# A change to a kernel

A Trainium2 kernel in raw Bass. Each change is traced through the code before it is run; then its result is given, and at the end why.

## The inputs

From the reference program:

~~~python
D_MODEL = 1024
BATCH = 1
SEQ = 256
DEPTH = 1
N_META = 16
BLOCK = 128
D_FF = 2816
EPS = 1e-6
NEG_INF = -1e30
MLA_HEADS = 8
MLA_Q_RANK = 256
MLA_KV_RANK = 128
MLA_NOPE_DIM = 64
MLA_ROPE_DIM = 32
MLA_QK_DIM = MLA_NOPE_DIM + MLA_ROPE_DIM
MLA_V_DIM = 64
ROPE_THETA = 10000.0
FOX_HEADS = 8
FOX_HEAD_DIM = 64
D_MIX = MLA_HEADS * MLA_V_DIM + FOX_HEADS * FOX_HEAD_DIM
IN_SPLITS = (MLA_Q_RANK, MLA_KV_RANK, MLA_ROPE_DIM, 3 * FOX_HEADS * FOX_HEAD_DIM, FOX_HEADS)
D_IN = sum(IN_SPLITS)
HG_HEADS = 8
HG_DK = 128
HG_DV = D_MODEL // HG_HEADS
HG_KW = HG_HEADS * HG_DK
HG_VW = HG_HEADS * HG_DV
HG_CHUNK = 32
CONV_WIDTH = D_MODEL
CONV_K = 31
IN_SIZES = (HG_KW, HG_KW, HG_VW, HG_VW, CONV_WIDTH, CONV_WIDTH, D_MODEL, D_MODEL)
IN_SPLITS_2 = tuple(int(s) for s in np.cumsum(IN_SIZES)[:-1])
N_IN = sum(IN_SIZES)
PEER_HEADS = 8
PEER_NKEYS = 128
PEER_EXPERTS = PEER_NKEYS * PEER_NKEYS
PEER_DQ = 256
PEER_TOPK = 16
PEER_BLOCK = 128
_drawn_inputs = setup_inputs
def setup_inputs(seed=0):
    out = dict(first_inputs(seed))
    for name, value in second_inputs(seed + 1).items():
        if name != "x":
            out[name + "_2"] = value
    return out
def setup_inputs(seed=0):
    import zlib
    import numpy as np
    out = dict(_drawn_inputs(seed))
    spreads = {}
    factors = {'g_ffn1': 5.328,
     'g_mix': 5.182,
     'g_cq': 8.0,
     'g_ckv': 8.0,
     'g_q_mla': 8.0,
     'g_k_mla': 8.0,
     'g_q_fox': 8.0,
     'g_k_fox': 8.0,
     'g_ffn2': 6.301,
     'ada_b_2': 3.912,
     'norm1_g_2': 8.0,
     'hg_norm_g_2': 45.881,
     'conv_b_2': 64.0,
     'conv_ln_g_2': 64.0,
     'conv_ln_b_2': 64.0,
     'norm2_g_2': 59.456,
     'final_g_2': 7.932}
    for name, (base, spread) in spreads.items():
        noise = np.random.default_rng([zlib.crc32(name.encode()), seed]).standard_normal(out[name].shape)
        drawn = base * np.exp(spread * noise) if base else spread * noise
        out[name] = jnp.asarray(drawn.astype(out[name].dtype))
    for name, factor in factors.items():
        out[name] = (out[name] * factor).astype(out[name].dtype)
    return out
~~~

## The kernel

This version passes the check below. Parts that the changes do not touch are left out, as marked.

~~~python
from contextlib import ExitStack
import numpy as np
import concourse.bass as bass
from concourse import mybir
F32 = mybir.dt.float32
F32R = mybir.dt.float32r
U32 = mybir.dt.uint32
ACT = mybir.ActivationFunctionType
ALU = mybir.AluOpType
AX_X = mybir.AxisListType.X
P = 128
D = 1024
KT = D // P
SEQ = 256
N_META = 16
T = N_META + SEQ
X0 = N_META
TT = SEQ // P
D_FF = 2816
FT = D_FF // P
EPS = 1e-6
HEADS = 8
QK = 96
NOPE = 64
ROPE = 32
HD = 64
# ... lines 27 to 32 left out
RING = 4
# ... lines 34 to 36 left out
ADA_Q = 4
# ... lines 38 to 61 left out
BASE = {}
_at = 0
for _name, _n in PARTS:
    BASE[_name] = _at
# ... lines 66 to 75 left out
N_COLS = _at
# ... lines 77 to 88 left out
        at = CON[name][0]
# ... lines 90 to 106 left out
    for at in (NOPE, NOPE + half):
# ... lines 108 to 123 left out
def runs(base, n, peel=0):
    at, out = base, []
# ... lines 126 to 134 left out
def each_piece(eng, base, n, body, peel=0):
    for at, turns in runs(base, n, peel):
# ... lines 137 to 142 left out
def program(nc, a, out):
    ctx = ExitStack()
    with ctx:
        def sb(name, shape, dt=F32):
            return ctx.enter_context(nc.sbuf_tensor(name, shape, dt))
        def sem(name):
            return ctx.enter_context(nc.semaphore(name))
        pairs = nc.dram_tensor("pairs", (NKEYS * NKEYS, 2 * D), F32, kind="Internal").ap()
        ps = ctx.enter_context(nc.psum_tensor("ps", [P, 8, 512], F32))
# ... lines 152 to 155 left out
        cols = sb("cols", [P, N_COLS])
        con = sb("con", [P, N_CONSTS])
        masks = sb("masks", [P, (len(LEVELS) - 1) * P], U32)
        rstd = sb("rstd", [P, T])
# ... lines 160 to 164 left out
        eps = sb("eps", [P, 1])
        warm = sb("warm", [P, 1])[:, :]
# ... lines 167 to 170 left out
        def place(at=None):
            if at is not None:
                spot[0] = at
        def view(*shape):
            n = int(np.prod(shape))
            assert spot[0] + n <= ARENA, (spot[0], n)
            v = arena[:, spot[0]:spot[0] + n]
            spot[0] += n
            names = "abcd"[:len(shape)]
            if len(shape) == 1:
                return v
            return v.rearrange(f"p ({' '.join(names)}) -> p {' '.join(names)}",
                               **dict(zip(names, shape)))
# ... lines 184 to 187 left out
        def C(name):
            at, n = CON[name]
            return con[:, at:at + n]
        def V(name, k=0, n=1):
            return cols[:, COL[name] + k:COL[name] + k + n]
# ... lines 193 to 198 left out
        split = spot[0]
        w_hi, w_hi_f = parts("w_hi", 4, HALF)
        w_lo, _ = parts("w_lo", 4, HALF)
        u_hi, u_hi_f = parts("u_hi", KT, T)
        u_lo, _ = parts("u_lo", KT, T)
        parts_end = spot[0]
        glu_lo, _ = parts("glu_lo", FT, T)
        act_g = view(RING, T)
        act_end = spot[0]
        place(phase)
        sq = view(KT, T)
        praw = view(12, T)
        assert spot[0] <= split, "the second feed-forward's first weights are split while the heads' outputs are used"
        lat_sq = act_g
# ... lines 213 to 218 left out
        ckvn = view(T)
        cumz = view(T)
# ... lines 221 to 226 stand in the diff
        fk = view(HEADS // 2, T)
        vM = view(3, HEADS * HD)
        vF = view(3, HEADS * HD)
# ... lines 230 to 310 left out
        part_u = sb("part_u", [P, 2, TT, TOPK], U32)
        eidx = sb("eidx", [P, HEADS * TT * TOPK], U32)
# ... lines 313 to 318 stand in the diff
        small_in = sem("small_in")
        final_in = sem("final_in")
# ... lines 321 to 324 left out
        set_up = sem("set_up")
# ... lines 326 to 328 left out
        sq_done = sem("sq_done")
        ss_done = sem("ss_done")
        sqrt_done = sem("sqrt_done")
        rstd_done = sem("rstd_done")
        u_scaled = sem("u_scaled")
        u_done = sem("u_done")
        hi_done = sem("hi_done")
        lo_done = sem("lo_done")
        half_used = sem("half_used")
        u_hi_done = sem("u_hi_done")
        u_lo_done = sem("u_lo_done")
        glu_made = sem("glu_made")
        glu_high = sem("glu_high")
        keys_in = sem("keys_in")
        silu_done = sem("silu_done")
        glu_done = sem("glu_done")
        down_done = sem("down_done")
        h_done = sem("h_done")
        proj_ev = sem("proj_ev")
        fv_ev = sem("fv_ev")
        lat_mm = sem("lat_mm")
        lat_sqrt = sem("lat_sqrt")
# ... lines 351 to 442 left out
        gain_mm = sem("gain_mm")
        out_done = sem("out_done")
# ... lines 445 to 451 stand in the diff
        GATES = [ACT.Silu, ACT.Sigmoid, ACT.Sigmoid]
# ... lines 453 to 455 left out
        LEVEL_BANKS = [2, 0]
# ... lines 457 to 459 left out
        def half_number(part, piece, e):
            return (piece - GAPS[part]) * 2 + e
# ... lines 462 to 465 left out
        NORM_COLS = [slice(0, T), slice(0, T), xc, xc, xc]
# ... lines 467 to 486 left out
        def _(sp):
            sp.dma_start(h[:, :, :], a["x_t"]).then_inc(x_in, 16)
            def load(piece, slot):
                sp.wait_ge(used, piece - (RING - 1))
                src = a["stream"][piece] if isinstance(piece, int) else \
                    a["stream"][bass.ds(piece, 1)].rearrange("o p m -> p (o m)")
                sp.dma_start(ring[:, slot, :], src).then_inc(landed[slot], 16)
            def load_ada(kt, q):
                sp.wait_ge(ada_step, kt * ADA_Q + (q + 3))
                n = kt * ADA_Q + q
                src = a["ada"][n] if isinstance(n, int) else a["ada"][bass.ds(n, 1)].rearrange("o p w -> p (o w)")
                sp.dma_start(ada_ring[:, q % 2, :], src).then_inc(ada_in[q % 2], 16)
            def pair_up(block):
                first = block * P if isinstance(block, int) else bass.ds(block * P, P)
# ... lines 501 to 516 left out
            first = RING + KT // 2 * 2 * RING
# ... lines 518 to 545 left out
        def _(pool):
            pool.memset(eps[:, :], EPS).then_inc(set_up, 1)
            for q in range(ADA_Q):
                pool.memset(ada_acc[:, q, :], 0.0).then_inc(ada_step, 1)
            def low(k, piece, slot, e):
                half = slot % 2 * 2 + e
                pool.wait_ge(hi_done, half_number(k, piece, e + 1))
                if e:
                    pool.wait_ge(lo_done, piece + (1 - GAPS[k]))
                    if isinstance(piece, int) and piece in (BASE["ffn2"], BASE["w_b"]):
                        pool.wait_ge(used, piece)
                _, lo, hi = w_parts(k)
                pool.tensor_tensor(lo[:, half, :], ring[:, slot, e * HALF:(e + 1) * HALF], hi[:, half, :], ALU.subtract
                                   ).then_inc(used if e else lo_done, 1)
# ... lines 560 to 564 left out
            pool.wait_ge(h_done, 3 * KT)
# ... lines 566 to 573 left out
            for n in range(ROWS):
# ... lines 575 to 581 left out
                elif SLOT_AT[n] >= ARENA_SLOTS:
                    pool.wait_ge(q_mm, q_pieces(RING_HEADS[SLOT_AT[n] - ARENA_SLOTS]))
                pool.indirect_dma_start(slot_of(n), None, pairs, bass.IndirectOffsetOnAxis(ap=eidx[:, n:n + 1], axis=0)
# ... lines 585 to 592 stand in the diff
                    act.wait_ge(landed[slot], turn * 16 + 16)
                if not isinstance(n, int) or n >= 4:
                    act.wait_ge(half_used, n - 3)
                half = slot % 2 * 2 + e
                act.activation(w_parts(k)[0][:, half, :], ring[:, slot, e * HALF:(e + 1) * HALF], ACT.Copy).then_inc(hi_done, 1)
            def high2(k, piece, slot, turn):
                for e in range(2):
                    high(k, piece + 2, (slot + 2) % RING, turn + (slot + 2) // RING, e)
# ... lines 601 to 621 stand in the diff
                act.wait_ge(ss_done, n + 1)
                act.activation(rstd[:, 0:w], ps[:, 0, 0:w], ACT.Sqrt, bias=eps[:, :]).then_inc(sqrt_done, 1)
            def ffn(k):
# ... lines 625 to 633 stand in the diff
                t = n % TT
                act.wait_ge(pT_mm, n + 1)
# ... lines 636 to 639 left out
                act.activation(probsT[:, n % 2, 0:full, :],
                               ps[:, bank, 0:full * P].rearrange("p (a b) -> p a b", b=P), ACT.Copy)
                act.activation(probsT[0:N_META, n % 2, full, :], ps[0:N_META, bank, full * P:full * P + P], ACT.Copy
                               ).then_inc(pT_ev, 1)
            def head_out(n):
                hd, t = divmod(n, TT)
                half = HD * (hd % 2)
# ... lines 647 to 683 stand in the diff
                           ).then_inc(fstat_sqrt, 1)
            for b in range(4):
                act.wait_ge(q_raw_mm, b + 1)
                src = ps[0:QK, HEAD_BANKS[b], :].rearrange("p (a t) -> p a t", a=2)
                act.activation(qm[0:QK, 2 * b:2 * b + 2, :], src, ACT.Copy, scale=V("g_q")[0:QK])
                act.activation(qsq[0:QK, 2 * b:2 * b + 2, :], src, ACT.Square).then_inc(q_raw_ev, 1)
            for hd in range(HEADS):
                act.wait_ge(k_raw_mm, hd + 1)
                src = ps[0:NOPE, HEAD_BANKS[hd % 4], 0:T]
                act.activation(km[0:NOPE, hd, :], src, ACT.Copy, scale=V("g_k")[0:NOPE])
                act.activation(ksq[0:NOPE, hd, :], src, ACT.Square).then_inc(k_raw_ev, 1)
            act.wait_ge(mstat_mm, 1)
            act.activation(mrms[:, 0:32], ps[:, 6, 0:32], ACT.Sqrt, bias=eps[:, :]).then_inc(mstat_sqrt, 1)
# ... lines 697 to 699 left out
            for t in range(3):
                n = P if t < 2 else N_META
                act.activation(vM[0:n, t, :], ps[0:n, t, :], ACT.Copy).then_inc(vm_ev, 1)
            fr = slice(FL_ROW, FL_ROW + HEADS)
            act.wait_ge(z_done, 3)
            act.activation(logf[fr, 1, :], logf[fr, 1, :], ACT.Exp, scale=-1.0).then_inc(f_exp, 1)
            act.wait_ge(f_exp, 1)
            act.activation(logf[fr, 2, :], logf[fr, 1, :], ACT.Ln, bias=1.0).then_inc(f_ln, 1)
            units = 2 * HEADS * TT
            for n in range(units):
# ... lines 710 to 714 left out
                act.activation(probs[:, n % 4, 0:keys_n], ps[:, n % 3, 0:keys_n], ACT.Exp,
                               bias=nmx[:, n:n + 1], scale=q_scale(hd, t),
# ... lines 717 to 721 left out
            probs_out(units - 2)
            head_out(units - 3)
# ... lines 724 to 734 stand in the diff
            for r in (1, 2):
                act.activation(lb[:, r], lb[:, r], ACT.Exp).then_inc(lb_e, 1)
            act.dma_start(keys, a["keys"]).then_inc(keys_in, 16)
            u_high(3)
            def z_copy(to, fn, piece, slot, turn):
                for e in range(2):
                    act.wait_ge(half_used, half_number(1, piece, e + 1))
# ... lines 742 to 768 left out
            act.activation(key, pre, ACT.Identity, scale=-1.0, bias=1.0).then_inc(f_done, 1)
            act.wait_ge(half_used, half_number(1, BASE["z_gate"] - 1, 2))
# ... lines 771 to 778 left out
            act.activation(sq2[:, :, :], z[:, 0], ACT.Square).then_inc(ln_act, 1)
# ... lines 780 to 782 left out
            act.activation(rstd[:, 0:SEQ], ps[:, LN_BANK, 0:SEQ], ACT.Sqrt, bias=eps[:, :]).then_inc(ln_act, 1)
# ... lines 784 to 790 left out
            act.activation(cv_hi[:, :, :], z[:, 0], ACT.Copy).then_inc(cv_hi_done, 1)
# ... lines 792 to 799 left out
            for b in range(4):
                act.wait_ge(oh_mm, b + 1)
                flat = slice(2 * b, 2 * b + 2)
                act.activation(o_h[:, flat, :].rearrange("p h t -> p (h t)"), ps[:, b, :], ACT.Copy).then_inc(oh_ev, 1)
                act.activation(sq2[:, flat, :].rearrange("p h t -> p (h t)"), ps[:, b, :], ACT.Square).then_inc(oh_ev, 1)
# ... lines 805 to 807 left out
            act.activation(o_rms, ps[:, 0, 0:2 * HEADS], ACT.Sqrt, bias=eps[:, :]).then_inc(on_act, 1)
# ... lines 809 to 815 left out
            for m in range(KT):
                late(12 + m)
                act.wait_ge(merged, m + 1)
                act.activation(m_hi[:, m, :], gates[:, 1, m, :], ACT.Copy).then_inc(m_hi_done, 1)
            norm(4, before=[lambda n=n: late(n) for n in range(20, 24)])
            def tok_copy(n):
                act.wait_ge(tok_mm, n + 1)
                act.activation(hf[:, n // 2, n % 2 * 512:n % 2 * 512 + 512], ps[:, 6 + n % 2, :], ACT.Copy).then_inc(tok_ev, 1)
# ... lines 824 to 826 left out
            def first_head(t):
                c = slice(t * P, (t + 1) * P)
                for e in range(2):
                    act.wait_ge(q_mm, t * 2 + e + 1)
                    act.activation(qh[:, 0, e, c], ps[:, e, c], ACT.Copy).then_inc(q_ev, 1)
# ... lines 832 to 836 left out
            def half_head(hd, e):
# ... lines 838 to 840 left out
                act.activation(qh[:, hd % 2, e, :], ps[:, q_bank(hd) + e, 0:SEQ], ACT.Copy).then_inc(q_ev, 1)
# ... lines 842 to 853 left out
            def mean_root(t):
                act.wait_ge(fin_step, FINAL_STEPS * t + 3)
                act.activation(fin[:, 2 * t + 1:2 * t + 2], fin[:, 2 * t:2 * t + 1], ACT.Sqrt, bias=eps[:, :],
                               scale=1.0 / D).then_inc(fin_act, 1)
            for g, group in enumerate(GROUPS):
# ... lines 859 to 863 left out
                for n in range(group.start, group.stop):
# ... lines 865 to 867 left out
                    act.activation(diag[:, n % DIAGS, :], ident, ACT.Copy, scale=wts[:, w:w + 1]).then_inc(diag_made, 1)
# ... lines 869 to 874 left out
                if g == GAIN_AFTER + 1:
                    act.wait_ge(gain_mm, 1)
                    for half in range(2):
                        act.activation(y_gain[:, half * 512:half * 512 + 512], ps[:, 6 + half, :], ACT.Copy).then_inc(tok_ev, 1)
# ... lines 879 to 882 left out
        def _(dve):
            steps = {}
            def then(ins, s):
                steps[s.name] = steps.get(s.name, 0) + 1
                ins.then_inc(s, 1)
                dve.wait_ge(s, steps[s.name])
            dve.wait_ge(cols_in, 16)
# ... lines 890 to 896 stand in the diff
                    dve.wait_ge(u_hi_done, KT * n + k + 1)
                    dve.tensor_tensor(u_lo[:, k, 0:w], u[:, k, 0:w], u_hi_f[:, k, 0:w], ALU.subtract).then_inc(u_lo_done, 1)
                def shifted(k):
                    dve.wait_ge(u_scaled, KT * (n - 3) + k + 1)
                    dve.tensor_scalar(u[:, k, 0:w], u[:, k, 0:w], shift(k), None, ALU.add).then_inc(u_done, 1)
                dve.wait_ge(sqrt_done, n + 1)
                dve.reciprocal(rstd[:, 0:w], rstd[:, 0:w]).then_inc(rstd_done, 1)
# ... lines 904 to 923 stand in the diff
                dve.wait_ge(hi_done, half_number(k, piece, 1))
                dve.tensor_tensor(w_lo[:, half, :], ring[:, slot, 0:HALF], w_hi_f[:, half, :], ALU.subtract).then_inc(lo_done, 1)
            def low2(k, piece, slot):
                low(k, piece + 2, (slot + 2) % RING)
            def ada_add(kt, q):
                dve.wait_ge(ada_in[q % 2], kt * 32 + (q // 2 * 16 + 16))
                dve.wait_ge(ada_step, kt * ADA_Q + (q + 1))
                dve.scalar_tensor_tensor(ada_acc[:, q, :], ada_ring[:, q % 2, :], silu_c[:, bass.ds(kt, 1)],
                                         ada_acc[:, q, :], ALU.mult, ALU.add).then_inc(ada_step, 1)
            def ffn(k):
                base = BASE["ffn2" if k else "ffn1"]
                w = SEQ if k else T
# ... lines 936 to 951 stand in the diff
                        low2(k, piece, piece % RING)
                else:
                    n = FT // (2 * RING)
# ... lines 955 to 959 left out
                    for piece in range(n * 2 * RING, FFN_P):
                        if piece < FT:
                            body(piece, piece % RING)
                        elif piece < FFN_P - 1:
                            low2(k, piece, piece % RING)
                        if piece % 2 and piece < KT * ADA_Q:
                            ada_add(piece // (2 * RING), piece % (2 * RING) // 2)
                c = slice(0, T) if k == 0 else xc
                for m in range(KT):
# ... lines 969 to 983 stand in the diff
            for k in range(2):
                dve.scalar_tensor_tensor(cqn[:, k, :], praw[:, k, xc], V("g_cq", k), lat_rms[:, 0, xc], ALU.mult, ALU.mult
                                         ).then_inc(lat_done, 1)
            dve.scalar_tensor_tensor(ckvn, praw[:, 2, :], V("g_ckv"), lat_rms[:, 1, :], ALU.mult, ALU.mult
# ... lines 988 to 997 left out
            dve.wait_ge(half_used, half_number(0, BASE["w_out"], 0))
            dve.tensor_scalar(km[pr, :, :], pe_all, V("g_k")[pr], None, ALU.mult).then_inc(kpe_done, 1)
# ... lines 1000 to 1002 left out
            dve.reciprocal(frms[0:N_META, 32:40], frms[0:N_META, 32:40]).then_inc(frec, 1)
# ... lines 1004 to 1044 left out
            then(dve.tensor_tensor_scan(cumz[fr, :], C("ones")[fr, 0:1].broadcast_to([HEADS, T]), logf[fr, 3, :], 0.0,
                                        ALU.mult, ALU.add), cum_done)
# ... lines 1047 to 1055 left out
            def scale_p(n):
# ... lines 1057 to 1059 left out
                dve.reciprocal(rinv[:, n:n + 1], rsum[:, n:n + 1]).then_inc(rinv_done, 1)
# ... lines 1061 to 1065 left out
            for n in range(units):
# ... lines 1067 to 1069 left out
                if n % 2 and n >= units // 2:
                    ada_add(KT // 2 + n // 8, n // 2 % ADA_Q)
# ... lines 1072 to 1080 stand in the diff
            ffn(1)
            norm(3, lambda k: gain1[:, k:k + 1], lambda k: ada[:, k:k + 1])
            dve.wait_ge(ada_mm, 2)
            then(dve.tensor_tensor(ada[:, 24:48], ps[:, 1, 24:48], V("ada_b", 24, 24), ALU.add), ada_done)
            then(dve.scalar_tensor_tensor(gain2[:, :], ada[:, 32:40], 1.0, V("norm2", 0, KT), ALU.add, ALU.mult), ada_done)
# ... lines 1086 to 1112 left out
            def z_low(n):
# ... lines 1114 to 1116 left out
                dve.wait_ge(hi_done, half_number(1, piece, e + 1))
# ... lines 1118 to 1151 left out
            def level_out(n):
# ... lines 1153 to 1155 left out
                src = ps[:, LEVEL_BANKS[n % 2]:LEVEL_BANKS[n % 2] + 2, :].rearrange("p k t -> p (k t)")
# ... lines 1157 to 1388 left out
        def _(pe):
# ... lines 1390 to 1394 left out
            def split_tile(dst, k, piece, slot, e, w, ready=None, x=(u_hi, u_lo)):
                half = slot % 2 * 2 + e
                hi, lo, _ = w_parts(k)
                parts_ready(k, piece, e)
                for b in range(KT):
                    if ready:
                        ready(b)
                    block = slice(b * P, (b + 1) * P)
                    pe.matmul(dst, hi[:, half, block], x[0][:, b, 0:w], start=(b == 0), stop=False)
                    pe.matmul(dst, hi[:, half, block], x[1][:, b, 0:w], start=False, stop=False)
                    mm = pe.matmul(dst, lo[:, half, block], x[0][:, b, 0:w], start=False, stop=(b == KT - 1))
                mm.then_inc(half_used, 1)
            def blk(slot, b):
                return ring[:, slot, b * P:(b + 1) * P]
            LAG = 3
            def square_mean(n, k):
# ... lines 1411 to 1417 stand in the diff
                for k in range(first, KT):
                    square_mean(n, k)
            def ffn(k):
                base = BASE["ffn2" if k else "ffn1"]
                w = SEQ if k else T
                def up(piece, slot, turn):
                    f = piece - (base - FT * k)
                    if not (k == 0 and isinstance(piece, int) and piece < RING):
                        pe.wait_ge(glu_done, f - (RING - 1))
# ... lines 1427 to 1435 stand in the diff
                    f = (piece - (base + FT)) * 2
                    for e in range(2):
                        half = slot % 2 * 2 + e
                        parts_ready(k, piece, e)
                        first = isinstance(f, int) and f + e == 0
# ... lines 1441 to 1447 left out
                        mm.then_inc(half_used, 1)
# ... lines 1449 to 1452 left out
                for m in range(KT):
                    block = slice(m * P, (m + 1) * P)
                    for e in range(2):
                        half = last % 2 * 2 + e
                        hi, lo = glu_hi[:, FT - 2 + e, 0:w], glu_lo[:, FT - 2 + e, 0:w]
                        pe.matmul(ps[:, m, 0:w], w_hi[:, half, block], hi, start=False, stop=False)
# ... lines 1459 to 1465 stand in the diff
                pe.sem_inc(half_used, 1)
            def ada_sums(first, end):
                pe.wait_ge(ada_step, KT * ADA_Q + ADA_Q)
                flat = ada_acc.rearrange("p q w -> p (q w)")
# ... lines 1470 to 1494 stand in the diff
                for e in range(2):
                    half = piece % 2 * 2 + e
                    parts_ready(0, piece, e)
                    for b in range(2):
                        k = p * 4 + e * 2 + b
                        wide = slice(b * 512, (b + 1) * 512)
                        for t, (at, n) in enumerate(token_tiles(0, 3)):
                            pe.matmul(ps[0:n, t, :], u_hi[:, k, at:at + n], w_hi[:, half, wide], start=(k == 0), stop=False)
                            pe.matmul(ps[0:n, t, :], u_lo[:, k, at:at + n], w_hi[:, half, wide], start=False, stop=False)
# ... lines 1504 to 1509 stand in the diff
                for s, (at, n) in enumerate(tiles):
                    for j in range(4):
                        col = 16 * kind + s * 8 + j * 2
                        mm = pe.matmul(ps[0:n, 6, col:col + 2], sq[:, 4 * kind + j, at:at + n], two, start=True, stop=True)
            mm.then_inc(fstat_mm, 1)
            pe.wait_ge(small_in, 16 * 3)
            pe.wait_ge(lat_done, 3)
            for b in range(4):
                for i in range(2):
                    hd = 2 * b + i
                    for k in range(2):
# ... lines 1521 to 1534 left out
            def fox_key(j):
                if j:
                    pe.wait_ge(fox_done, (4, 8, 9)[j - 1])
                spread(ps[:, FK_BANKS[j], :], frms, 1, j, token_tiles(0, 3)).then_inc(fk_mm, 1)
# ... lines 1539 to 1546 left out
            pe.wait_ge(fv_ev, 3)
# ... lines 1548 to 1595 left out
            def scores_of(n):
# ... lines 1597 to 1611 left out
                pe.matmul(ps[:, n % 3, keys_n - P:keys_n], ident, C("neg_mask"), start=False, stop=True).then_inc(s_mm, 1)
            def turn_probs(n):
# ... lines 1614 to 1621 left out
                pe.transpose(ps[0:N_META, bank, full * P:(full + 1) * P],
                             probs[:, n % 4, full * P:full * P + N_META], ident).then_inc(pT_mm, 1)
# ... lines 1624 to 1646 left out
            for p in range(4):
# ... lines 1648 to 1650 left out
                for e in range(2):
                    m = 2 * p + e
                    for b in range(KT):
                        mm = pe.matmul(ps[:, m, 0:SEQ], blk(slot, e * KT + b), oT[:, b, 0:SEQ], start=(b == 0), stop=(b == KT - 1))
# ... lines 1655 to 1662 stand in the diff
            def z_piece(piece, slot, turn):
                m = (piece - BASE["z"]) * 2
                for e in range(2):
                    if not isinstance(m, int) or m + e >= 4:
                        pe.wait_ge(z_ev, m + e - 3)
                    first = isinstance(m, int) and m + e == 0
                    split_tile(ps[:, Z_BANKS[slot % 2 * 2 + e], 0:SEQ], 1, piece, slot, e, SEQ,
                               (lambda b: pe.wait_ge(u_lo_done, 3 * KT + b + 1)) if first else None)
            each_piece(pe, BASE["z"], 16, z_piece, peel=2)
            pe.wait_ge(ada_done, 4)
            for p in range(4):
                piece = BASE["zi"] + p
                slot = piece % RING
                for e in range(2):
# ... lines 1677 to 1687 left out
                    mm.then_inc(half_used, 1)
# ... lines 1689 to 1765 left out
            def last_product(name, first, x, ready=None):
                for m in range(KT):
# ... lines 1768 to 1770 left out
                    elif first < 2 * KT or m < 4:
                        pe.wait_ge(dense_ev, first + m - 3)
                    else:
                        pe.wait_ge(h_done, 3 * KT + m - 3)
# ... lines 1775 to 1815 left out
            def first_head(t):
                slot = BASE["wq"] % RING
                c = slice(t * P, (t + 1) * P)
                if t == 0:
                    pe.wait_ge(landed[slot], BASE["wq"] // RING * 16 + 16)
# ... lines 1821 to 1827 stand in the diff
                    pe.wait_ge(q_mm, q_pieces(0))
                    pe.sem_inc(used, 1)
# ... lines 1830 to 1902 left out
def layout(x):
# ... lines 1904 to 1908 left out
    w_in = f["w_in"][0]
# ... lines 1910 to 1922 left out
    cols = np.zeros((P, N_COLS), np.float32)
# ... lines 1924 to 1962 left out
~~~

## The check

Each version is built for the chip and then run in the instruction-level simulator with its race detector on. The run must end, and the outputs must be finite and agree with the reference within bounds. A version can fail by a data race, a semaphore race, a deadlock, NaN or inf, wrong values, a read of memory that it has not written, or a refusal by the build. The simulator fills memory that was never written with NaN and refuses most reads of bytes that still belong to an earlier tile. The race detector takes semaphore waits and drains, with what follows from them, as order. Queue order serves between TensorE's matmuls and transposes, except in the row-tile case below; on another engine it does not order a compute instruction's write after an earlier compute instruction's read, whatever the distance. It also counts as data races, when nothing orders them, two engines on one PSUM bank and 32-partition quadrant, reads included; two matmuls from different row tiles of one tiling mode into one bank and quadrant; and two Pool instructions in which different Q7 cores both read or both write the same 16 partitions, the cores being counted from each operand's start partition. A wait on an engine's compute instruction covers its earlier compute instructions. Most reads of SBUF or PSUM bytes last written under another tensor's name are refused, padding included.

## Change 1, to the kernel above

~~~diff
--- before.py
+++ after.py
@@ -221,6 +221,7 @@
         ncumz = view(T)
         logf = view(4, T)
         pe_sq = view(T)
+        rtok = view(3)
         assert spot[0] <= act_end - RING * T
         place(split)
         fqz = view(HEADS, SEQ)
@@ -313,6 +314,10 @@
         landed = [sem(f"weights_landed{i}") for i in range(RING)]
         used = sem("weights_used")
         x_in = sem("x_in")
+        gate_scaled = sem("gate_scaled")
+        proj_sq = sem("proj_sq")
+        rt_mm = sem("rt_mm")
+        rt_ev = sem("rt_ev")
         cols_in = sem("cols_in")
         con_in = sem("con_in")
         mask_in = sem("mask_in")
@@ -445,7 +450,10 @@
         assert N_PIECES % RING == 2
         block = ctx.enter_context(nc.Block())
         xc = slice(X0, T)
-        PROJ_BANKS = 6
+        PROJ_BANKS = [1, 2, 3, 4, 5, 0, 1, 2, 0, 3, 4, 5]
+        PROJ_HELD = [0, 0, 0, 0, 0, 0, 1, 2, 6, 3, 4, 5]
+        STAT_BANKS = [7, 0, 0, 0, 0]
+        RAW_GAINS = ["g_ffn1", "g_mix", "g_ffn2"]
         HEAD_BANKS = [3, 4, 5, 7]
         FK_BANKS = [2, 0, 1, 2]
         NORM_BANKS = [0, 1, 2, 6]
@@ -585,8 +593,8 @@
                                         ).then_inc(landing(n)[0], 16)
         @block.scalar
         def _(act):
+            act.dma_start(cols[:, :], a["cols"]).then_inc(cols_in, 16)
             act.dma_start(con[:, :], a["con"]).then_inc(con_in, 16)
-            act.dma_start(cols[:, :], a["cols"]).then_inc(cols_in, 16)
             def high(k, piece, slot, turn, e):
                 n = half_number(k, piece, e)
                 if e == 0:
@@ -601,21 +609,30 @@
             def u_high(n):
                 w = NORM_COLS[n].stop - NORM_COLS[n].start
                 for k in range(KT):
-                    act.wait_ge(u_done, KT * n + k + 1)
+                    act.wait_ge(u_done, KT * (n - 3) + k + 1)
                     act.activation(u_hi[:, k, 0:w], u[:, k, 0:w], ACT.Copy).then_inc(u_hi_done, 1)
+            def raw_high(n, k):
+                c = NORM_COLS[n]
+                if n:
+                    act.wait_ge(h_done, KT * (n - 1) + k + 1)
+                act.activation(u_hi[:, k, 0:c.stop - c.start], h[:, k, c], ACT.Copy, scale=V(RAW_GAINS[n], k)
+                               ).then_inc(u_hi_done, 1)
+            def raw_square(n, k):
+                c = NORM_COLS[n]
+                act.activation(sq[:, k, 0:c.stop - c.start], h[:, k, c], ACT.Square).then_inc(sq_done, 1)
+            def raw_root(n):
+                w = NORM_COLS[n].stop - NORM_COLS[n].start
+                act.wait_ge(ss_done, n + 1)
+                act.activation(rstd[:, 0:w], ps[:, STAT_BANKS[n], 0:w], ACT.Sqrt, bias=eps[:, :]).then_inc(sqrt_done, 1)
             def norm(n, between=(), before=()):
                 c = NORM_COLS[n]
                 w = c.stop - c.start
-                if n == 0:
-                    act.wait_ge(x_in, 16)
-                    act.wait_ge(set_up, 1)
                 dst = sq if n < 3 else sq2
                 act.activation(warm, eps[:, :], ACT.Sqrt)
                 for k in range(KT):
                     if k < len(before):
                         before[k]()
-                    if n:
-                        act.wait_ge(h_done, KT * (n - 1) + k + 1)
+                    act.wait_ge(h_done, KT * (n - 1) + k + 1)
                     act.activation(dst[:, k, 0:w], h[:, k, c], ACT.Square).then_inc(sq_done, 1)
                 for part in between:
                     part()
@@ -625,9 +642,11 @@
                 base = BASE["ffn2" if k else "ffn1"]
                 w = SEQ if k else T
                 def body(piece, slot, turn):
-                    act.wait_ge(half_used, half_number(k, piece, 1))
-                    act.activation(act_g[:, slot, 0:w], ps[:, 2 * slot, 0:w], ACT.Silu).then_inc(silu_done, 1)
-                    high2(k, piece, slot, turn)
+                    ahead = piece + 2, (slot + 2) % RING, turn + (slot + 2) // RING
+                    high(k, *ahead, 0)
+                    act.wait_ge(gate_scaled, piece - (base - FT * k) + 1)
+                    act.activation(act_g[:, slot, 0:w], act_g[:, slot, 0:w], ACT.Silu).then_inc(silu_done, 1)
+                    high(k, *ahead, 1)
                 each_piece(act, base, FT, body, peel=0 if k else RING)
                 each_piece(act, base + FT, FFN_P - FT - 1, lambda *piece: high2(k, *piece))
             def probs_out(n):
@@ -647,37 +666,53 @@
                 act.wait_ge(o_mm, n + 1)
                 act.activation(oT[half:half + HD, hd // 2, t * P:(t + 1) * P],
                                ps[half:half + HD, 5 + n % 2, 0:P], ACT.Copy).then_inc(o_ev, 1)
-            norm(0, [lambda: high(0, 0, 0, 0, 0), lambda: high(0, 0, 0, 0, 1)])
-            u_high(0)
+            act.wait_ge(set_up, 1)
+            act.activation(warm, eps[:, :], ACT.Sqrt)
+            act.wait_ge(cols_in, 16)
+            act.wait_ge(x_in, 16)
+            for k in range(KT // 2):
+                raw_high(0, k)
+            high(0, 0, 0, 0, 0)
+            for k in range(KT // 2, KT):
+                raw_high(0, k)
+            high(0, 0, 0, 0, 1)
+            for k in range(KT):
+                raw_square(0, k)
             for e in range(2):
                 high(0, 1, 1, 0, e)
-            act.wait_ge(cols_in, 16)
+            raw_root(0)
             act.activation(silu_c[:, :], V("c", 0, KT), ACT.Silu).then_inc(silu_c_done, 1)
             ffn(0)
-            norm(1, [lambda: high2(0, BASE["w_in"] - 1, (BASE["w_in"] - 1) % RING, (BASE["w_in"] - 1) // RING)])
+            act.activation(warm, eps[:, :], ACT.Sqrt)
+            for k in range(KT):
+                raw_high(1, k)
+                raw_square(1, k)
+            high2(0, BASE["w_in"] - 1, (BASE["w_in"] - 1) % RING, (BASE["w_in"] - 1) // RING)
+            raw_root(1)
             act.dma_start(wuq[:, :, :], a["wuq"]).then_inc(small_in, 16)
             act.dma_start(wuk, a["wuk"]).then_inc(small_in, 16)
             act.dma_start(wuv, a["wuv"]).then_inc(small_in, 16)
             act.dma_start(masks[:, :], a["masks"]).then_inc(mask_in, 16)
-            u_high(1)
+            def proj_square(i):
+                if i != 3:
+                    act.wait_ge(proj_ev, i + 1)
+                    act.activation(lat_sq[:, i, :] if i < 3 else sq[:, i - 4, :], praw[:, i, :], ACT.Square).then_inc(proj_sq, 1)
             for i in range(12):
                 piece = BASE["w_in"] + i // 2
-                act.wait_ge(half_used, half_number(0, piece, i % 2 + 1))
-                src = ps[:, i % PROJ_BANKS, 0:T]
-                copy = act.activation(praw[:, i, :], src, ACT.Copy)
-                if i == 3:
-                    copy.then_inc(proj_ev, 1)
-                else:
-                    act.activation(lat_sq[:, i, :] if i < 3 else sq[:, i - 4, :], src, ACT.Square).then_inc(proj_ev, 1)
                 high(0, piece + 2, (piece + 2) % RING, (piece + 2) // RING, i % 2)
+                if i >= 2:
+                    proj_square(i - 2)
                 if i == 8:
                     act.wait_ge(lat_mm, 1)
                     act.activation(lat_rms[:, 0, :], ps[:, 6, 0:T], ACT.Sqrt, bias=eps[:, :]).then_inc(lat_sqrt, 1)
                     act.activation(lat_rms[:, 1, :], ps[:, 7, 0:T], ACT.Sqrt, bias=eps[:, :]).then_inc(lat_sqrt, 1)
+            for i in (10, 11):
+                proj_square(i)
+            act.wait_ge(rt_ev, 2)
             act.wait_ge(half_used, half_number(0, BASE["w_out"], 0))
             for t in range(3):
                 n = P if t < 2 else N_META
-                act.activation(vF[0:n, t, :], ps[0:n, t, :], ACT.Copy).then_inc(fv_ev, 1)
+                act.activation(vF[0:n, t, :], ps[0:n, t, :], ACT.Copy, scale=rtok[0:n, t:t + 1]).then_inc(fv_ev, 1)
             act.wait_ge(fstat_mm, 1)
             act.activation(frms[:, 0:32], ps[:, 6, 0:32], ACT.Sqrt, bias=eps[:, :]).then_inc(fstat_sqrt, 1)
             act.activation(frms[0:N_META, 32:40], ps[0:N_META, 6, 32:40], ACT.Sqrt, bias=eps[0:N_META, :]
@@ -724,11 +759,15 @@
             probs_out(units - 1)
             head_out(units - 2)
             head_out(units - 1)
-            for piece in range(BASE["ffn2"], BASE["ffn2"] + 2):
-                for e in range(2):
-                    high(1, piece, piece % RING, piece // RING, e)
-            norm(2)
-            u_high(2)
+            act.activation(warm, eps[:, :], ACT.Sqrt)
+            for k in range(KT):
+                raw_high(2, k)
+                raw_square(2, k)
+                if k in (3, 5):
+                    piece = BASE["ffn2"] + (k - 3) // 2
+                    for e in range(2):
+                        high(1, piece, piece % RING, piece // RING, e)
+            raw_root(2)
             ffn(1)
             norm(3, [lambda: high2(1, BASE["z"] - 1, (BASE["z"] - 1) % RING, (BASE["z"] - 1) // RING)])
             act.wait_ge(lb_step, 3)
@@ -890,7 +929,18 @@
             then(dve.tensor_tensor(lb[:, 0], V("lb0", 0, KT), V("lb1", 0, KT), ALU.max), lb_step)
             then(dve.tensor_tensor(lb[:, 1], V("lb0", 0, KT), lb[:, 0], ALU.subtract), lb_step)
             then(dve.tensor_tensor(lb[:, 2], V("lb1", 0, KT), lb[:, 0], ALU.subtract), lb_step)
-            def norm(n, gain, shift=None, split=True):
+            def raw_low(n, k):
+                c = NORM_COLS[n]
+                w = c.stop - c.start
+                dve.wait_ge(u_hi_done, KT * n + k + 1)
+                dve.scalar_tensor_tensor(u_lo[:, k, 0:w], h[:, k, c], V(RAW_GAINS[n], k), u_hi_f[:, k, 0:w],
+                                         ALU.mult, ALU.subtract).then_inc(u_lo_done, 1)
+            def raw_rstd(n):
+                w = NORM_COLS[n].stop - NORM_COLS[n].start
+                dve.wait_ge(sqrt_done, n + 1)
+                dve.reciprocal(rstd[:, 0:w], rstd[:, 0:w]).then_inc(rstd_done, 1)
+                dve.wait_ge(rstd_done, n + 1)
+            def norm(n, gain, shift, split=True):
                 c = NORM_COLS[n]
                 w = c.stop - c.start
                 def u_low(k):
@@ -904,20 +954,14 @@
                 dve.wait_ge(rstd_done, n + 1)
                 for k in range(KT):
                     ins = dve.scalar_tensor_tensor(u[:, k, 0:w], h[:, k, c], gain(k), rstd[:, 0:w], ALU.mult, ALU.mult)
-                    if shift is None:
-                        ins.then_inc(u_done, 1)
-                        if k >= 2:
-                            u_low(k - 2)
-                    else:
-                        ins.then_inc(u_scaled, 1)
-                        if k:
-                            shifted(k - 1)
-                        if split and k >= 3:
-                            u_low(k - 3)
-                if shift is not None:
-                    shifted(KT - 1)
+                    ins.then_inc(u_scaled, 1)
+                    if k:
+                        shifted(k - 1)
+                    if split and k >= 3:
+                        u_low(k - 3)
+                shifted(KT - 1)
                 if split:
-                    for k in range(KT - 2 if shift is None else KT - 3, KT):
+                    for k in range(KT - 3, KT):
                         u_low(k)
             def low(k, piece, slot):
                 half = slot % 2 * 2
@@ -936,16 +980,20 @@
                 def body(piece, slot):
                     f = piece - (base - FT * k)
                     g = act_g[:, slot, 0:w]
+                    dve.wait_ge(half_used, half_number(k, piece, 1))
+                    dve.tensor_tensor(g, ps[:, 2 * slot, 0:w], rstd[:, 0:w], ALU.mult).then_inc(gate_scaled, 1)
+                    low2(k, piece, slot)
                     dve.wait_ge(silu_done, f + 1)
+                    dve.tensor_tensor(g, g, rstd[:, 0:w], ALU.mult).then_inc(glu_made, 1)
                     dve.wait_ge(half_used, half_number(k, piece, 2))
+                    dve.wait_ge(glu_made, f * 2 + 1)
                     dve.tensor_tensor(g, g, ps[:, 2 * slot + 1, 0:w], ALU.mult).then_inc(glu_made, 1)
-                    dve.wait_ge(glu_made, f + 1)
+                    dve.wait_ge(glu_made, f * 2 + 2)
                     dve.tensor_copy(glu_hi[:, bass.ds(piece - base, 1), 0:w].rearrange("p o t -> p (o t)"), g).then_inc(glu_high, 1)
                     dve.wait_ge(glu_high, f + 1)
                     dve.tensor_tensor(glu_lo[:, bass.ds(piece - base, 1), 0:w].rearrange("p o t -> p (o t)"), g,
                                       glu_hi_f[:, bass.ds(piece - base, 1), 0:w].rearrange("p o t -> p (o t)"), ALU.subtract
                                       ).then_inc(glu_done, 1)
-                    low2(k, piece, slot)
                 if k:
                     each_piece(dve, base, FT, lambda piece, slot, turn: body(piece, slot))
                     for piece in range(base + FT, base + FFN_P - 1):
@@ -969,15 +1017,33 @@
                     dve.wait_ge(down_done, KT * k + m + 1)
                     dve.scalar_tensor_tensor(h[:, m, c], ps[:, m, 0:w], 0.5, h[:, m, c], ALU.mult, ALU.add
                                              ).then_inc(h_done, 1)
+                    if k == 0 and m:
+                        raw_low(1, m - 1)
+                if k == 0:
+                    raw_low(1, KT - 1)
                 low2(k, base + FFN_P - 1, (base + FFN_P - 1) % RING)
+            for k in range(KT // 2):
+                raw_low(0, k)
             low(0, 0, 0)
-            norm(0, lambda k: V("g_ffn1", k))
+            for k in range(KT // 2, KT):
+                raw_low(0, k)
             low(0, 1, 1)
+            raw_rstd(0)
             dve.wait_ge(silu_c_done, 1)
             ffn(0)
-            norm(1, lambda k: V("g_mix", k))
-            for n in range(2 * ADA_Q):
+            raw_rstd(1)
+            for i in range(12):
+                dve.wait_ge(half_used, half_number(0, BASE["w_in"] + i // 2, i % 2 + 1))
+                dve.tensor_tensor(praw[:, i, :], ps[:, PROJ_BANKS[i], 0:T], rstd[:, 0:T], ALU.mult).then_inc(proj_ev, 1)
+                if i % 2:
+                    ada_add(KT // 2 + i // 2 // ADA_Q, i // 2 % ADA_Q)
+                if i == 8:
+                    dve.wait_ge(rt_mm, 1)
+                    dve.tensor_copy(rtok[:, 0:2], ps[:, 7, T:T + 2]).then_inc(rt_ev, 1)
+                    dve.tensor_copy(rtok[0:N_META, 2:3], ps[0:N_META, 7, T + 2:T + 3]).then_inc(rt_ev, 1)
+            for n in range(6, 2 * ADA_Q):
                 ada_add(KT // 2 + n // ADA_Q, n % ADA_Q)
+            dve.wait_ge(proj_ev, 12)
             dve.wait_ge(lat_sqrt, 2)
             dve.reciprocal(lat_rms[:, :, :], lat_rms[:, :, :]).then_inc(mrec_done, 1)
             dve.wait_ge(mrec_done, 1)
@@ -1072,9 +1138,13 @@
             for m in range(KT):
                 dve.wait_ge(wo_mm, m + 1)
                 dve.tensor_tensor(h[:, m, xc], h[:, m, xc], ps[:, m, 0:SEQ], ALU.add).then_inc(h_done, 1)
-            for piece in range(BASE["ffn2"], BASE["ffn2"] + 2):
-                low(1, piece, piece % RING)
-            norm(2, lambda k: V("g_ffn2", k))
+                if m in (4, 6):
+                    piece = BASE["ffn2"] + (m - 4) // 2
+                    low(1, piece, piece % RING)
+                if m:
+                    raw_low(2, m - 1)
+            raw_low(2, KT - 1)
+            raw_rstd(2)
             dve.wait_ge(ada_mm, 1)
             then(dve.tensor_tensor(ada[:, 0:24], ps[:, 1, 0:24], V("ada_b", 0, 24), ALU.add), ada_done)
             then(dve.scalar_tensor_tensor(gain1[:, :], ada[:, 8:16], 1.0, V("norm1", 0, KT), ALU.add, ALU.mult), ada_done)
@@ -1411,7 +1481,7 @@
                 w = NORM_COLS[n].stop - NORM_COLS[n].start
                 src = sq if n < 3 else sq2
                 pe.wait_ge(sq_done, KT * n + k + 1)
-                mm = pe.matmul(ps[:, 0, 0:w], C("mean_d"), src[:, k, 0:w], start=(k == 0), stop=(k == KT - 1))
+                mm = pe.matmul(ps[:, STAT_BANKS[n], 0:w], C("mean_d"), src[:, k, 0:w], start=(k == 0), stop=(k == KT - 1))
                 if k == KT - 1:
                     mm.then_inc(ss_done, 1)
             def norm(n, first=0):
@@ -1427,9 +1497,19 @@
                     first = isinstance(piece, int) and piece == base
                     if k and isinstance(piece, int) and piece == base + 2:
                         pe.wait_ge(ada_done, 1)
+                    if k and first:
+                        pe.wait_ge(h_done, KT + 2 * slot + 1)
                     for e in range(2):
+                        if k == 0 and isinstance(piece, int) and piece == RING - 1 and e:
+                            pe.wait_ge(sqrt_done, 1)
                         split_tile(ps[:, 2 * slot + e, 0:w], k, piece, slot, e, w,
                                    (lambda b: pe.wait_ge(u_lo_done, KT * 2 * k + b + 1)) if first and e == 0 else None)
+                        if first and e == 1 - k:
+                            if k == 0:
+                                pe.wait_ge(con_in, 16)
+                            norm(2 * k)
+                            if k:
+                                ada_sums(0, 24)
                 each_piece(pe, base, FT, up, peel=0 if k else RING)
                 pe.wait_ge(glu_done, FT * (k + 1))
                 def down(piece, slot, turn):
@@ -1459,7 +1539,7 @@
                         pe.matmul(ps[:, m, 0:w], w_hi[:, half, block], lo, start=False, stop=False)
                         mm = pe.matmul(ps[:, m, 0:w], w_lo[:, half, block], hi, start=False, stop=(e == 1))
                     mm.then_inc(down_done, 1)
-                    if m >= LAG:
+                    if k and m >= LAG:
                         square_mean(2 * k + 1, m - LAG)
                 pe.wait_ge(down_done, KT * (k + 1))
                 pe.sem_inc(half_used, 1)
@@ -1470,25 +1550,32 @@
                 for m in range(first, end):
                     mm = pe.matmul(ps[:, 1, m:m + 1], flat[:, m * P:(m + 1) * P], C("ones")[:, 0:1], start=True, stop=True)
                 mm.then_inc(ada_mm, 1)
-            pe.wait_ge(con_in, 16)
-            norm(0)
             ffn(0)
-            norm(1, KT - LAG)
             def token_tiles(first, n):
                 return [(first + s * P, min(P, T - first - s * P)) for s in range(n)]
             for p in range(6):
                 piece = BASE["w_in"] + p
                 for e in range(2):
                     i = 2 * p + e
-                    if i >= PROJ_BANKS:
-                        pe.wait_ge(proj_ev, i - PROJ_BANKS + 1)
-                    split_tile(ps[:, i % PROJ_BANKS, 0:T], 0, piece, piece % RING, e, T,
+                    if PROJ_HELD[i]:
+                        pe.wait_ge(proj_ev, PROJ_HELD[i])
+                    elif PROJ_BANKS[i]:
+                        pe.wait_ge(h_done, PROJ_BANKS[i] + 1)
+                    else:
+                        pe.wait_ge(sqrt_done, 2)
+                    split_tile(ps[:, PROJ_BANKS[i], 0:T], 0, piece, piece % RING, e, T,
                                (lambda b: pe.wait_ge(u_lo_done, KT + b + 1)) if i == 0 else None)
+                    if i == 0:
+                        norm(1)
                 if p == 2:
-                    pe.wait_ge(proj_ev, 3)
+                    pe.wait_ge(proj_sq, 3)
                     for k in range(2):
                         pe.matmul(ps[:, 6, 0:T], C("mean_256"), lat_sq[:, k, :], start=(k == 0), stop=(k == 1))
                     pe.matmul(ps[:, 7, 0:T], C("mean_128"), lat_sq[:, 2, :], start=True, stop=True).then_inc(lat_mm, 1)
+                    pe.wait_ge(rstd_done, 2)
+                    for t, (at, n) in enumerate(token_tiles(0, 3)):
+                        mm = pe.matmul(ps[0:n, 7, T + t:T + t + 1], rstd[0:1, at:at + n], C("ones")[0:1, 0:1], start=True, stop=True)
+                    mm.then_inc(rt_mm, 1)
             pe.wait_ge(proj_ev, 9)
             for p in range(2):
                 piece = BASE["w_in"] + 6 + p
@@ -1504,6 +1591,7 @@
                             mm = pe.matmul(ps[0:n, t, :], u_hi[:, k, at:at + n], w_lo[:, half, wide], start=False, stop=(k == KT - 1))
                     mm.then_inc(half_used, 1)
             pe.wait_ge(proj_ev, 12)
+            pe.wait_ge(proj_sq, 11)
             pe.wait_ge(lat_sqrt, 2)
             two = C("mean_64").rearrange("p (e d) -> p d e", e=2)[:, 0, :]
             for kind, tiles in ((0, token_tiles(X0, 2)), (1, token_tiles(0, 3))):
@@ -1655,8 +1743,6 @@
                     mm.then_inc(wo_mm, 1)
                 pe.wait_ge(wo_mm, 2 * p + 2)
                 pe.sem_inc(used, 1)
-            norm(2)
-            ada_sums(0, 24)
             ffn(1)
             norm(3, KT - LAG)
             ada_sums(24, 48)
@@ -1821,7 +1907,7 @@
                 for e in range(2):
                     for b in range(KT):
                         if t == 0 and e == 0:
-                            pe.wait_ge(u_done, 4 * KT + b + 1)
+                            pe.wait_ge(u_done, KT + b + 1)
                         mm = pe.matmul(ps[:, e, c], blk(slot, e * KT + b), u[:, b, c], start=(b == 0), stop=(b == KT - 1))
                     mm.then_inc(q_mm, 1)
                 if t == TT - 1:
~~~

### Trace

1. Hunks in order.
- `rtok = view(3)` goes in the arena after `pe_sq`; the assert on `act_end - RING * T` stays.
- Semaphores `gate_scaled`, `proj_sq`, `rt_mm`, `rt_ev` are new.
- `PROJ_BANKS` becomes a list, with `PROJ_HELD`, `STAT_BANKS`, `RAW_GAINS`.
- ACT: the `cols` load moves before `con`; `raw_high`, `raw_square`, `raw_root` replace `norm` for n = 0, 1, 2; SiLU reads `act_g` in place; `proj_square` reads `praw`; `vF` is scaled by `rtok`.
- DVE: `raw_low`, `raw_rstd`; the FFN body multiplies by `rstd` twice; `praw` is written by DVE from PSUM; `rtok` is copied from bank 7.
- PE: statistics move inside `up` and the projection; tiny transposing matmuls write bank 7 columns T to T+2; `u_done` counts drop by 3·KT.

2. Algebra. The u parts now hold x·g, without rstd. FFN: gate·rstd → `silu`, then `g*rstd`, then times the raw up product. That equals silu(gate·r)·up·r. Projection: `praw` = product·rstd, which is right for latent and fox rows; fox values get `rtok` per token. With i == 3 (rope and gate rows) also scaled. The algebra closes.

3. Counts of `u_hi_done`. raw 0 gives 8, raw 1 gives 16, raw 2 gives 24, norm 3 waits `KT*n+k+1` from 24. `u_lo_done` likewise: PE's norm 3 wait `3*KT+b+1`, FFN2's `KT*2*k+b+1` = 17 on. `u_done` now comes only from norms 3 and 4: `shifted` increments 8 per norm, `u_high(3)` waits `KT*0+k+1`, and `first_head` waits `KT+b+1`. These agree. `u_scaled` was already counted from n-3.

4. Start of the program. ACT waits `set_up`, `cols_in`, `x_in`, then `raw_high(0,k)` reads `h` and `cols`. DVE's `raw_low(0,k)` waits `u_hi_done` k+1, which follows ACT's waits on x and cols; DVE also waits `cols_in`. ACT `high(0,0,0,0,0)` sits after four raw_highs; DVE takes four raw_lows then `low(0,0,0)`, which waits `hi_done` 1. Pool's half needs `hi_done` 2. No cycle here.

5. Statistic for n = 0. `up` at piece 0: e = 0 split_tile into bank 0, then e = 1 into bank 1, then `first and e == 1 - k` → e == 1: `norm(0)` into bank 7. Piece RING-1 = 3, e = 1 uses bank 7; it waits `sqrt_done` 1, which covers ACT's read. `sq_done` reaches 8 after ACT's squares. ACT then does `high(0,1,1,0,e)`: n = 2, 3, below 4, no `half_used` wait. `raw_root(0)` waits `ss_done` 1, given after PE's piece 0. PE's piece 0 needs hi and lo of piece 0 only. This closes. `con` is waited before `norm`.

6. FFN1 body, piece 0. ACT: `high(0, 2, 2, 0, 0)` has n = 4, so it waits `half_used` 1: PE's piece 0 e 0. Then `gate_scaled` 1. DVE: `half_used` 1, reads bank 0 and `rstd` after `raw_rstd(0)`. Next DVE `low2` for piece 2 waits `hi_done` half 1 of piece 2, which ACT gave before its `gate_scaled` wait; then DVE waits `silu_done`, which ACT gives without needing anything later. ACT `high(…,1)` then waits `half_used` n-3 = 2: PE's piece 0 e 1. Is the `w_lo` half free when DVE writes it? `hi_done` follows ACT's wait `half_used` 1, the same half's release; transitive order covers it. Closed.

7. The SiLU in place. `g` is written by DVE (`gate_scaled`), read and written by ACT (`silu_done`), multiplied by DVE after `silu_done`, then `glu_made` f·2+1 and f·2+2. Totals: 2 per f, 22 per FFN; FFN2 f runs 22 to 43 and starts at 44. It matches with `f = piece - (base - FT * k)`. Slot reuse four pieces later: DVE's write of `act_g[slot]` follows DVE's own reads of `g` in the `tensor_tensor` giving `glu_lo`. That write-after-read on DVE has no queue order: is there a wait? For f = 4, DVE has waited `glu_high` only to f = 3's value 4, which comes before the glu_lo op of f = 3, but covers earlier instructions, including f = 0's glu_lo. Closed.

8. Bank reuse in `up`. For piece ≥ 4, `glu_done, f-3` covers reads of both banks of that slot, since the bank reads precede it on DVE. For FFN1 pieces 0 to 3 there are no earlier readers except bank 7's. The wait also covers `gate_scaled`'s read. Could PE's wait at piece 3, e = 1 on `sqrt_done` block? ACT reaches `raw_root(0)` unconditionally. Then pieces 2 and 3 need `high`: in `ffn(0)` body piece 0 supplies piece 2, body piece 1 supplies 3. Fine.

9. End of FFN1. `down_done` m drives `h` in DVE, then `raw_low(1, m-1)` waits `u_hi_done` KT+m; ACT `raw_high(1,k)` waits `h_done` k+1. ACT overwrites `u_hi` after FFN1's up reads: `down_done` on PE is later. DVE's `u_lo` writes follow `u_hi_done`. DVE reads `h` in `raw_low` and same-engine `h` write: its wait on `u_hi_done` m follows ACT's `h_done` wait, so order is present. `sq` writes in `raw_square(1)`: `sq` lies at `phase`, before `split`; FFN1's statistic matmuls read it earlier, with PE done. ACT's first `sq` write follows `down_done`, covered.

10. `low2` at the end of `ffn` on DVE and ACT's `high2(BASE["w_in"]-1)`. In ACT this comes after all eight raw_high/raw_square. The piece argument makes it `w_in`+1. `raw_high(1,7)` needs `h_done` 8, and DVE gives `h_done` before `raw_low(1,7)`; `low2` follows and waits on ACT's high. `high` needs `half_used` n-3, given by PE including `sem_inc` after down. `raw_low(1,7)` needs `u_hi_done` 16. No cycle. The split of piece `w_in`+0 came from the previous `high2` loop, whose last index is FFN_P-2 → FFN_P. Consistent with 2 ahead.

11. Projection banks. i = 0 bank 1: waits `h_done` 2, the release of down's bank 1. i = 1..4 banks 2 to 5 wait `h_done` 3 to 6. `norm(1)` after i = 0 writes bank 0, read by DVE's `h_done` 1; covered by `h_done` 2. i = 5 uses bank 0, held 0 → `sqrt_done` 2. i = 6 bank 1 held 1 (i = 0); i = 7 bank 2 held 2 (i = 1); i = 8 bank 0 held 6 (i = 5); i = 9 bank 3 held 3; i = 10 bank 4 held 4; i = 11 bank 5 held 5. All right. Banks 6 and 7 at p == 2: their last readers are `h_done` 7 and 8; PE's wait there is `proj_sq` 3. ACT's squares come after `raw_high(1,7)`, which waited `h_done` 8. Transitive order covers it.

12. Projection loop, ACT versus DVE. ACT i: `high(0, piece+2, …, i%2)` waits `half_used` through n-3, i.e. PE's tile i; then `proj_square(i-2)` waits `proj_ev` i-1. DVE tile 0 waits `half_used` for piece 0 e 0, after `raw_rstd(1)`, which waits `sqrt_done` 2. ACT's `raw_root(1)` needs `ss_done` 2, after PE's tile 0. DVE's `low` is where in this loop? The passing code's DVE also has none here, so Pool does both halves. DVE's wait for i = 8 on `rt_mm` 1: PE issues it after tile 5; needs `proj_sq` 3, i.e. ACT i = 4. ACT at i = 4 needs `half_used` of tile 4 and `proj_ev` 3. Closed.

13. The bank 7 transposes. After `mean_128` writes columns 0 to T-1, the `rt` matmuls write columns 272 to 274 of the same bank with `start=True`. They clear bits only; column data stays, since nothing accumulates afterward. But ACT reads bank 7 for `lat_rms[:, 1]` after `lat_mm` 1, while PE writes bank 7 with the `rt` matmuls. `lat_mm` is attached to the `mean_128` matmul, before the `rt` matmuls. Does ACT's read wait on `rt_mm`? ACT at i == 8: `high(…)` waits `half_used` for tile 8; PE gives that after tile 8, which follows the p == 2 block (after tile 5). MATMULs complete in order, so ACT's tile-8 wait covers the `rt` matmuls. The same number: i = 8, piece `w_in`+4, n-3 corresponds to tile 8's end. Closed for PE against ACT.

14. ACT against DVE on bank 7. At i == 8 ACT runs `act.activation(lat_rms[:, 1, :], ps[:, 7, 0:T], …)`, incrementing `lat_sqrt` to 2. DVE at i == 8 runs `dve.tensor_copy(rtok[:, 0:2], ps[:, 7, T:T + 2])` after `rt_mm` 1 and after `proj_ev`'s tile 8. Does DVE wait on `lat_sqrt` before it? Its `lat_sqrt` 2 wait comes only after the loop, following `proj_ev` 12. Does ACT wait on DVE's `rt_ev`? That wait is after the whole ACT loop. Other edges: ACT before its read waited `proj_ev` 7 (`proj_square(6)`), below DVE's i = 8 copy. DVE waited `half_used` tile 8 from PE, and `ada_step`/`ada_in`, none fed by ACT's `lat_sqrt`. PE up to tile 8 waits `proj_ev` 6 and `proj_sq` 3, not `lat_sqrt`.

15. So both engines are released by tile 8's `half_used`, and ACT's bank 7 read and DVE's bank 7 read are unordered, in the same quadrants. The check counts two engines on one bank and quadrant, reads included; the Trainium skill's PSUM page likewise names a ScalarE read with a VectorE read as a collision.

16. Remaining places, briefly. `rtok` is read by ACT after `rt_ev` 2, and partitions 0 to 15 of column 2 are written. The `rt` matmul takes K = 1 from partition 0 for both operands; legal. FFN2: `ada_sums(0,24)` writes bank 1 between e 0 and e 1 of the first piece; the release of bank 1 to the e = 1 tile depends on `ada_done` 1 only for piece base+2, whose slot is 2 past the first. With the first piece at slot 2 (banks 4, 5), base+2 lands on slot 0 (banks 0, 1), so that closes.

17. Ranking. The bank 7 overlap has no ordering edge in either direction, whatever the schedule; the other inspected accesses close. It arises at i == 8 of the projection, before anything that could give wrong values. The forecast is a data race on PSUM bank 7 between ACT's `lat_rms` square root and DVE's `rtok` copies.

Verdict before the run: it fails with a data race (chance of passing: 8 in 100).

### Result

The version failed with a data race.

~~~text
PsumBankConflict: PSUM bank conflict (core 0): Activation READ(ps) and the earlier DVE READ(ps) both use PSUM bank 7, partitions 0-31, and nothing orders them: the earlier instruction is DVE instruction #205 and engine Activation is only synchronized with DVE instructions through #200.
Prior Instruction I-4790 : DVE TensorCopy out=[dt.float32@arena_set+33538:[[34816, 16], [1, 1]]] in=[dt.float32@ps_set+3858:[[4096, 16], [1, 1]]]  update:S[rt_ev]++1
Current Instruction I-2451 : ACT Activation out=[dt.float32@arena_set+30576:[[34816, 128], [1, 272]]] in=[dt.float32@ps_set+3584:[[4096, 128], [1, 272]], dt.float32@eps_set:[[1, 128], [1, 1]], 1, 0] func=ActivationFunctionType.Sqrt  update:S[lat_sqrt]++1
~~~

## Trying a fix

Steps 14 and 15 found this. The earlier access is DVE's third-column `rtok` copy, increment `rt_ev`; the later is ACT's bank 7 `Sqrt`, increment `lat_sqrt`. ACT knows DVE only through #200, the copy is #205. ACT must wait for `rt_ev` 2 first; making DVE wait instead would stall it on ACT's next weights.

~~~diff
--- before.py
+++ after.py
@@ -705,4 +705,5 @@
                 if i == 8:
                     act.wait_ge(lat_mm, 1)
+                    act.wait_ge(rt_ev, 2)
                     act.activation(lat_rms[:, 0, :], ps[:, 6, 0:T], ACT.Sqrt, bias=eps[:, :]).then_inc(lat_sqrt, 1)
                     act.activation(lat_rms[:, 1, :], ps[:, 7, 0:T], ACT.Sqrt, bias=eps[:, :]).then_inc(lat_sqrt, 1)
~~~

The second `rt_ev` increment comes from the last `rtok` copy, so both copies precede ACT's bank 7 read. DVE reaches them through tile 8, `rt_mm` and its `ada_add` calls. Tile 8 uses high parts that ACT made at `i == 4`, and `rt_mm` needs `proj_sq` 3, also given by then, so no cycle appears. Later arena reuse, especially the early `raw_high(2, k)` writes, rests partly on left-out lines and remains the main risk. Chance of passing: 77 in 100.

The patched version passed the check.

The pass confirms that the bank 7 pair is now ordered; the patched version was not run on a chip. One wait cures the fault and keeps the whole change. Standing before both roots, it also holds back ACT's bank 6 root, which needed no such order. The later `act.wait_ge(rt_ev, 2)` is now redundant.

## Why change 1 failed

Two engines on one bank and quadrant need an order between them even when both only read and their columns differ; the check states this. Before the change ACT alone read bank 7 between the `mean_128` matmul and the bank's next use. A chip would be harmed if the reads overlap in time: the Trainium skill's PSUM page measures ScalarE-read with VectorE-read as `PSUM_COLLISION` with wrong data.

The trace in hindsight. Steps 14 and 15 decided it, naming the engines, the bank and the ACT read that the message names; step 14 quotes the first `rtok` copy, and the message names the second.

Step 7 is false in one count: "2 per f, 22 per FFN". With `FT` = 22 it is 44 increments of `glu_made` per FFN, as its own "starts at 44" requires.

Step 12's "Pool does both halves" rests on left-out lines. Step 16's "first piece at slot 2" rests on the left-out value of `BASE["ffn2"]`; the printed pieces (33 of the first feed-forward, 8 of `w_in`, 4 of `w_out`) point instead to 45, slot 1, if nothing left out lies between, and then the wait at `base + 2` still comes before slot 0 at `base + 3`.

The pass of the patched version shows that the bank reuse, counts and waits which the patch left alone meet the check, the early `raw_high(2, k)` writes included; it settles nothing about the chip.

To carry over. When a change parks a small result in spare columns of a PSUM bank that another engine still reads, check that waits, directly or through other engines, order any two engines' accesses to that bank and quadrant, because the hazard goes by bank and quadrant, with reads included and columns ignored.
